# A change to a kernel

A Trainium2 kernel in Tile for eight cores. Each change is traced through the code before it is run; then its result is given, and at the end why.

## The inputs

From the reference program:

~~~python
D_MODEL = 2048
BATCH = 1
SEQ = 512
DEPTH = 2
HEAD_DIM = 128
N_MIX_HEADS = 8
GDN_QK_HEADS = 4
MIX_WIDTH = N_MIX_HEADS * HEAD_DIM
GDN_QK_WIDTH = GDN_QK_HEADS * HEAD_DIM
N_MEM = 256
MEM_HEADS = 4
MEM_WIDTH = MEM_HEADS * HEAD_DIM
CONV_WIDTH = 4
GDN_CHUNK = 64
SB_BLOCK = 128
SB_SUB = 32
PEER_HEADS = 4
PEER_NKEYS = 128
PEER_EXPERTS = PEER_NKEYS * PEER_NKEYS
PEER_QDIM = 256
PEER_HALF = PEER_QDIM // 2
PEER_HALF_TOPK = 16
PEER_TOPK = 8
PEER_BLOCK = 128
N_MIXERS = 2
N_GDN_LAYERS = (DEPTH + 1) // 2
N_SB_LAYERS = DEPTH // 2
DN_ALPHA = (2.0 * DEPTH) ** 0.25
DN_BETA = (8.0 * DEPTH) ** -0.25
LN_EPS = 1e-5
RMS_EPS = 1e-6
GDN_CONV_CH = 2 * GDN_QK_WIDTH + MIX_WIDTH
GDN_IN = 2 * GDN_QK_WIDTH + 2 * MIX_WIDTH + 2 * N_MIX_HEADS + MEM_WIDTH
SB_IN = 3 * MIX_WIDTH + MEM_WIDTH
kernel_name = 'hybrid_gdn_stickbreak_peer_deepnorm'
~~~

The reference program's inputs, by name, type and shape, before any split over the cores:

~~~text
x: bfloat16 [1, 512, 2048]
mem: bfloat16 [1, 256, 2048]
gdn_w_in: bfloat16 [1, 2048, 3600]
gdn_conv: bfloat16 [1, 4, 2048]
gdn_a_log: bfloat16 [1, 8]
gdn_dt_bias: bfloat16 [1, 8]
gdn_onorm: bfloat16 [1, 128]
sb_w_in: bfloat16 [1, 2048, 3584]
mem_w_kv: bfloat16 [2, 2048, 1024]
w_out: bfloat16 [2, 1536, 2048]
ln_mix_g: bfloat16 [2, 2048]
ln_mix_b: bfloat16 [2, 2048]
peer_w_q: bfloat16 [2, 2048, 1024]
peer_keys: bfloat16 [2, 2, 128, 128]
peer_u: bfloat16 [2, 16384, 2048]
peer_v: bfloat16 [2, 16384, 2048]
ln_ffn_g: bfloat16 [2, 2048]
ln_ffn_b: bfloat16 [2, 2048]
~~~

## The kernel

This version passes the check below. Parts that the changes do not touch are left out, as marked.

~~~python
import math
from concourse import mybir
import concourse.bass as bass
from concourse.kernels.custom_comms.mesh import tile_mesh_allgather_device, tile_mesh_alltoall_device
AX = ("core_a", "core_b", "hbm")
ALU = mybir.AluOpType
AF = mybir.ActivationFunctionType
F32 = mybir.dt.float32
BF = mybir.dt.bfloat16
U32 = mybir.dt.uint32
I32 = mybir.dt.int32
P = 128
# ... lines 13 to 18 stand in the diff
        "mem_w_kv": (None, None, AX),
        "mem": (None, AX, None),
        "gdn_a_log": (None, AX),
# ... lines 22 to 25 left out
def kernel(tc, ins, outs):
    nc = tc.nc
    with (
        tc.tile_pool(name="const", bufs=1) as cp,
        tc.tile_pool(name="work", bufs=1) as wp,
        tc.tile_pool(name="psum", bufs=8, space=bass.MemoryType.PSUM) as pp,
    ):
        emit(tc, nc, ins, outs, cp, wp, pp)
def emit(tc, nc, ins, outs, cp, wp, pp):
    X = mybir.AxisListType.X
    nc.scalar.preload_act_table_set("natural_log_exp_and_others")
    def bank(dtype=F32, shape=None):
# ... lines 38 to 44 stand in the diff
    gdn_cm = tc.tile_pool(name="gdn", bufs=1)
    gp = gdn_cm.__enter__()
    ident = cp.tile([P, P], BF, name="ident")
    nc.gpsimd.memset(ident[:], 0.0)
    nc.gpsimd.affine_select(out=ident[:], in_=ident[:], pattern=[[-1, P]], compare_op=ALU.not_equal, fill=1.0, base=0, channel_multiplier=1)
    x_in = ins["x"]
    win = ins["gdn_w_in"]
    w0 = win[0]
    conv = ins["gdn_conv"]
    xt = [slotA([P, 2048]) for _ in range(4)]
    for t in range(4):
        nc.sync.dma_start(out=xt[t][:], in_=x_in[0, t * P:(t + 1) * P, :])
    spid = nc.sync.partition_id()
    sqh = spid // 2
    cw = gp.tile([13, P], BF, name="cw")
    nc.sync.dma_start(out=cw[0:4, :], in_=conv[0, :, bass.ds(sqh * 128, 128)])
    nc.sync.dma_start(out=cw[4:8, :], in_=conv[0, :, bass.ds(sqh * 128 + 512, 128)])
    nc.sync.dma_start(out=cw[8:12, :], in_=conv[0, :, bass.ds(spid * 128 + 1024, 128)])
    wba = gp.tile([P, 16, 32], BF, name="wba")
    nc.vector.memset(wba[:], 0.0)
    nc.scalar.dma_start(out=wba[:, :, 0:16], in_=w0[:, 3072:3088].rearrange("(k p) c -> p k c", p=P))
    nc.scalar.dma_start(out=cw[12:13, :], in_=ins["gdn_onorm"][0:1, :])
    alog = gp.tile([P, 2], BF, name="alog")
    nc.scalar.dma_start(out=alog[:, 0:1], in_=ins["gdn_a_log"][0].partition_broadcast(P))
    nc.scalar.dma_start(out=alog[:, 1:2], in_=ins["gdn_dt_bias"][0].partition_broadcast(P))
    def load_cols(b, src2d, off, ncols):
        nc.sync.dma_start(out=b[:], in_=src2d[:, bass.ds(off, ncols)].rearrange("(k p) c -> p k c", p=P))
        return b
    wk_ = load_cols(slotA([P, 16, 128]), w0, sqh * 128 + 512, 128)
    wq_ = load_cols(slotA([P, 16, 128]), w0, sqh * 128, 128)
    wv_ = load_cols(slotA([P, 16, 128]), w0, spid * 128 + 1024, 128)
    memr = gp.tile([32, 2048], BF, name="Ul")
    nc.scalar.dma_start(out=memr[:], in_=ins["mem"][0, :, :])
    xown = []
# ... lines 79 to 105 stand in the diff
            b = slotB([P, 2, 1024])
            nc.sync.dma_start(out=b[:], in_=ins["peer_w_q"][l, i * 256:(i + 1) * 256, :].rearrange("(k p) c -> p k c", p=P))
            r.append(b)
        return r
    def gconst(name, shape, dtype, pool=cp):
        return pool.tile(shape, dtype, name=name)
# ... lines 112 to 118 left out
    mstr = gconst("mstr", [P, P], BF)
    nc.gpsimd.memset(mstr[:], 0.0)
    nc.gpsimd.affine_select(out=mstr[:], in_=mstr[:], pattern=[[1, P]], compare_op=ALU.is_gt, fill=NEG, base=0, channel_multiplier=-1)
# ... lines 122 to 125 left out
    for n in range(2):
        nc.gpsimd.tensor_copy(id4[:, n, :], ident[:])
# ... lines 128 to 130 left out
    ntri = gconst("ntri", [P, P], BF)
    nc.gpsimd.memset(ntri[:], -1.0)
    nc.gpsimd.affine_select(out=ntri[:], in_=ntri[:], pattern=[[-1, P]], compare_op=ALU.is_ge, fill=0.0, base=0, channel_multiplier=1)
    nones = gconst("nones", [P, P], BF)
    nc.gpsimd.memset(nones[:], -1.0)
    mul01 = gconst("mul01", [P, P], F32)
# ... lines 137 to 140 left out
    epsl = gconst("epsl", [P, 4], F32)
# ... lines 142 to 144 left out
    ppid = nc.tensor.partition_id()
    def evac(i, out, in_):
        if i % 2:
            nc.scalar.copy(out=out, in_=in_)
        else:
            nc.vector.tensor_copy(out, in_)
    man = tc.manual_schedule(engines={mybir.EngineType.PE})
    man.__enter__()
    xT = gp.tile([P, 16, 512], BF, name="xT")
    for t in range(4):
        for g in range(2):
            ps = bank(BF, [P, 8, P])
            for j in range(8):
                nc.tensor.transpose(ps[:, j, :], xt[t][:, (g * 8 + j) * P:(g * 8 + j + 1) * P], ident[:])
            evac(g if t < 3 else 0, xT[:, g * 8:(g + 1) * 8, t * P:(t + 1) * P], ps[:])
    cps = bank(BF, [P, 13])
    nc.tensor.transpose(cps[:], cw[:], ident[0:13, 0:13])
# ... lines 162 to 164 left out
    diag = slotB([P, 12, P])
    for i in [4, 5, 6, 7, 0, 1, 2, 3, 8, 9, 10, 11]:
        nc.gpsimd.tensor_scalar(out=diag[:, i, :], in0=ident[:], scalar1=cwT[:, i:i + 1], scalar2=0.0, op0=ALU.mult, op1=ALU.add)
    mps = bank(BF, [P, 16, 32])
    for j in range(16):
        nc.tensor.transpose(mps[:, j, :], memr[:, bass.DynSlice(j, P, step=16)], ident[0:32, 0:32])
    memTs = gp.tile([P, 16, 32], BF, name="memTs")
    nc.vector.tensor_copy(memTs[:], mps[:])
# ... lines 173 to 181 stand in the diff
            b = slotB([P, 16, P])
# ... lines 183 to 191 stand in the diff
    nc.vector.tensor_tensor(out=hs32[:], in0=hs32[:], in1=ident[:, 96:128], op=ALU.add)
    hs32b = gconst("hs32b", [P, 32], BF)
    nc.vector.tensor_copy(hs32b[:], hs32[:])
    quad = gconst("quad", [P, 4, 32], F32)
    nc.vector.tensor_scalar(out=quad[:], in0=hs32[:].unsqueeze(1).to_broadcast([P, 4, 32]), scalar1=1.0 / 2048, scalar2=None, op0=ALU.mult)
    sel4 = gconst("sel4", [P, 4, 4, 32], BF)
    nc.gpsimd.tensor_copy(sel4[:], ident[:].rearrange("p (q t) -> p q t", q=4).unsqueeze(2).to_broadcast([P, 4, 4, 32]))
# ... lines 199 to 208 left out
    for i in range(4):
        for c in range(4):
            kb = c * 4 + i
            nc.tensor.matmul(ba_ps[c * 32:(c + 1) * 32, :], lhsT=wba[:, kb, :], rhs=xT[:, kb, :], start=(i == 0), stop=(i == 3))
    ba = gp.tile([P, 512], F32, name="KA")
    nc.scalar.copy(out=ba[:], in_=ba_ps[:])
    def proj(w, ps, rng=range(16)):
        for kb in rng:
            nc.tensor.matmul(ps[:], lhsT=w[:, kb, :], rhs=xT[:, kb, :], start=(kb == 0), stop=(kb == 15))
# ... lines 218 to 226 left out
    def padded(ps, i):
        pb = gp.tile([P, 515], BF, name="pb%d" % i)
        nc.gpsimd.memset(pb[:, 0:3], 0.0)
        nc.scalar.copy(out=pb[:, 3:515], in_=ps[:])
# ... lines 231 to 295 left out
        ps = bank()
# ... lines 297 to 306 left out
    r1 = row_bcast(0, mstr)
# ... lines 308 to 313 left out
    nc.vector.tensor_tensor(out=U[:], in0=e1[:], in1=g1[:], op=ALU.mult)
# ... lines 315 to 319 left out
    for l in range(7):
        eng = nc.vector if l < 4 else nc.gpsimd
        eng.tensor_tensor(out=Ul(l), in0=U[:], in1=lmask[:, l:l + 1, :].to_broadcast([P, 4, P]), op=ALU.mult)
    ecol = gp.tile([P, 4, 4], F32, name="ecol")
    nc.gpsimd.tensor_scalar(out=ecol[:, 0, :], in0=spc[:, 4:8], scalar1=-1.0, scalar2=0.0, op0=ALU.mult, op1=ALU.add)
    nc.gpsimd.tensor_copy(ecol[:, 1, :], lc[:, 0:4])
    nc.gpsimd.tensor_tensor(out=ecol[:, 2, :], in0=lc[:, 8:12], in1=gcum, op=ALU.subtract)
    nc.gpsimd.tensor_copy(ecol[:, 3, :], lc[:, 8:12])
    eexp = gp.tile([P, 4, 4], F32, name="eexp")
# ... lines 329 to 340 stand in the diff
            y = bank(F32, [P, 2, P])
            for i in range(2):
                nc.tensor.matmul(y[:, i, :], lhsT=Ul(l)[:, hf * 2 + i, :], rhs=(ident[:] if l == 0 else Pm[hf][:, i, :]), start=True, stop=True)
            z = gp.tile([P, 2, P], BF, name="invz", bufs=4)
            nc.vector.scalar_tensor_tensor(out=z[:], in0=y[:], scalar=-1.0, in1=id4[:], op0=ALU.mult, op1=ALU.add)
            zz.append(z)
        return zz
    def inv_pq(l, zz):
        for hf in range(2):
            z = zz[hf]
            if l == 0:
                Pm[hf] = z
                q0 = gp.tile([P, 2, P], BF, name="invq", bufs=4)
                nc.vector.tensor_tensor(out=q0[:], in0=id4[:], in1=Ul(0)[:, hf * 2:hf * 2 + 2, :], op=ALU.subtract)
                Qm[hf] = q0
                continue
            if l < 6:
# ... lines 358 to 361 left out
                nc.scalar.copy(out=p1[:], in_=pn[:])
# ... lines 363 to 367 left out
            evac(hf, q1[:], qn[:])
            Qm[hf] = q1
    fills = []
    def fill(k=1):
# ... lines 372 to 428 stand in the diff
    env = {}
    def f_sq():
        env["sq"] = silu(cvq)
    def f_qn():
        env["qn"] = normed(env["sq"], 0, SCALE)
# ... lines 434 to 436 left out
    def f_r3():
        env["e2"] = decay(row_bcast(4, minc))
    def f_g2():
        qh_ = env["qn"]
# ... lines 441 to 443 left out
        nc.gpsimd.tensor_tensor(out=eqqg[:, 1], in0=qh_[:], in1=eqqg[:, 0], op=ALU.mult)
        nc.vector.tensor_tensor(out=KA[:, :, 128:256], in0=env["e2"][:], in1=g2[:], op=ALU.mult)
    def f_v(a, b):
        proj(wv_, psv, range(a, b))
    def f_cv():
        pbv = padded(psv, 2)
        env["cvv"] = pbv
    def f_cv2():
        cv = conv(env["cvv"], 2)
        vh = gp.tile([P, 4, P], BF, name="silu2")
        silu(cv, vh[:].rearrange("p a b -> p (a b)"))
        env["vh"] = vh
    zps = bank()
    def f_z(a, b):
        proj(wz_, zps, range(a, b))
    def bc(i):
        return eexp[:, i, :].unsqueeze(2).to_broadcast([P, 4, P])
    def f_tk():
        tk = bank(BF, [P, 4, P])
        for n in range(4):
            nc.tensor.transpose(tk[:, n, :], kh_[:, n, :], ident[:])
        nc.vector.tensor_tensor(out=VK[:, :, 128:256], in0=tk[:], in1=bc(1), op=ALU.mult)
        nc.vector.tensor_tensor(out=KA[:, :, 0:128], in0=tk[:], in1=bc(2), op=ALU.mult)
    def f_tv():
        tv = bank(BF, [P, 4, P])
        for n in range(4):
            nc.tensor.transpose(tv[:, n, :], env["vh"][:, n, :], ident[:])
        nc.vector.tensor_tensor(out=VK[:, :, 0:128], in0=tv[:], in1=bc(0), op=ALU.mult)
    kvmine = gp.tile([P, 2, 256], BF, name="kvmine")
    kvps = {}
    def f_kv(l, c):
        if c == 0:
            kvps[l] = bank(F32, [P, 256])
        ps = kvps[l]
        for kb in range(c * 8, c * 8 + 8):
# ... lines 479 to 495 stand in the diff
        [lambda: f_kv(0, 0)],
        [f_cv2, f_qn],
        [lambda: f_kv(0, 1), f_tk],
# ... lines 499 to 503 left out
        [lambda: f_z(6, 10), lambda: next(ma)],
# ... lines 505 to 513 left out
    silu(zps, z2[:])
    uw = gp.tile([P, 4, 256], BF, name="uw")
    for hf in range(2):
        ps = bank(F32, [P, 2, 256])
        for i in range(2):
            nc.tensor.matmul(ps[:, i, :], lhsT=Qm[hf][:, i, :], rhs=VK[:, hf * 2 + i, :], start=True, stop=True)
        for i in range(2):
            evac(i, uw[:, hf * 2 + i, :], ps[:, i, :])
    GT = gp.tile([P, 4, P], BF, name="pb2")
    AT = gp.tile([P, 4, P], BF, name="silu2")
    ops = bank(F32, [P, 4, P])
    S = [None] * 4
    bps = bank(F32, [P, 3, P])
    xps = {}
    def mk_x(n):
        ps = bank(F32, [P, 256])
        nc.tensor.matmul(ps[:], lhsT=uw[:, n, 128:256], rhs=KA[:, n, :], start=True, stop=True)
        if n < 3:
            nc.vector.scalar_tensor_tensor(out=AT[:, n, :], in0=ident[:], scalar=eexp[:, 3, n:n + 1], in1=ps[:, 0:128], op0=ALU.mult, op1=ALU.subtract)
        nc.vector.tensor_tensor(out=GT[:, n, :], in0=eqqg[:, 1, n, :], in1=ps[:, 128:256], op=ALU.subtract)
    def mk_s(n):
        nc.tensor.matmul(bps[:, n, :], lhsT=KA[:, n, 0:128], rhs=uw[:, n, 0:128], start=True, stop=(n == 0))
        if n > 0:
            nc.tensor.matmul(bps[:, n, :], lhsT=AT[:, n, :], rhs=S[n][:], start=False, stop=True)
        s_ = gp.tile([P, P], BF, name="state", bufs=3)
        nc.scalar.copy(out=s_[:], in_=bps[:, n, :])
        S[n + 1] = s_
    def mk_o(n):
        nc.tensor.matmul(ops[:, n, :], lhsT=uw[:, n, 0:128], rhs=KA[:, n, 128:256], start=True, stop=(n == 0))
        if n > 0:
            nc.tensor.matmul(ops[:, n, :], lhsT=S[n][:], rhs=GT[:, n, :], start=False, stop=True)
# ... lines 545 to 548 left out
    mk_s(1)
    mk_x(3)
    mk_o(1)
# ... lines 552 to 558 stand in the diff
    ofl = ops[:].rearrange("p a b -> p (a b)")
    nc.scalar.activation(osq[:], ofl, AF.Square)
    sps = bank()
    nc.tensor.matmul(sps[:], lhsT=onesb[:], rhs=osq[:], start=True, stop=True)
    ot = gp.tile([P, 512], F32, name="th", bufs=3)
    nc.vector.scalar_tensor_tensor(out=ot[:], in0=z2[:], scalar=onh, in1=ofl, op0=ALU.mult, op1=ALU.mult)
# ... lines 565 to 588 stand in the diff
        return d
# ... lines 590 to 596 stand in the diff
            r.append(t)
        return r
# ... lines 599 to 605 stand in the diff
        nc.scalar.activation(scr[:], r[:], AF.Square, accum_out=m2[:, 1:2])
        yield
        ps = bank(F32, [P, 2])
        nc.tensor.matmul(ps[:], lhsT=quadm, rhs=m2[:], start=True, stop=True)
        mm = wp.tile([P, 2], F32, name="lnmm", bufs=2)
        nc.vector.tensor_copy(mm[:], ps[:])
        var = wp.tile([P, 1], F32, name="lnvar", bufs=2)
        nc.vector.scalar_tensor_tensor(out=var[:], in0=mm[:, 0:1], scalar=mm[:, 0:1], in1=mm[:, 1:2], op0=ALU.mult, op1=ALU.subtract)
        nc.vector.tensor_scalar(out=var[:], in0=var[:], scalar1=-1.0, scalar2=1.0e-5, op0=ALU.mult, op1=ALU.add)
        rs = wp.tile([P, 1], F32, name="lnrs", bufs=2)
        nc.gpsimd.tensor_tensor(out=rs[:], in0=var[:], in1=epsl[:, 2:3], op=ALU.pow)
        nc.vector.scalar_tensor_tensor(out=r[:], in0=r[:], scalar=mm[:, 0:1], in1=g[:], op0=ALU.subtract, op1=ALU.mult)
        yield
        xo = wp.tile([P, 512], BF, name="xres", bufs=4)
        nc.vector.scalar_tensor_tensor(out=xo[:], in0=r[:], scalar=rs[:], in1=b[:], op0=ALU.mult, op1=ALU.add)
        res.append(xo)
    def warm(n):
# ... lines 623 to 636 stand in the diff
            q, j = kb // 4, kb % 4
            for h in range(4):
                nc.tensor.matmul(qp[h * 32:(h + 1) * 32, :], lhsT=xTo[:, j, q, :], rhs=wpq[kb // 2][:, kb % 2, h * 256:(h + 1) * 256], start=(kb == 0), stop=(kb == 15))
        yield
        qs = wp.tile([P, 2, P], BF, name="pq", bufs=2)
        nc.vector.tensor_copy(qs[:].rearrange("p a b -> p (a b)"), qp[:])
        tp = bank(BF, [P, 2, P])
        for j in range(2):
            nc.tensor.transpose(tp[:, j, :], qs[:, j, :], ident[:])
        yield
        qT = wp.tile([P, 2, P], BF, name="pqT", bufs=2)
        nc.vector.tensor_copy(qT[:], tp[:])
# ... lines 649 to 651 left out
        yield
# ... lines 653 to 677 left out
        nc.vector.tensor_tensor(out=oh4, in0=oh4, in1=sif[:].unsqueeze(2).to_broadcast([P, 2, 8, 8]), op=ALU.mult)
        e2 = wp.tile([P, 2, 8], F32, name="e2s", bufs=2)
        nc.vector.tensor_reduce(out=e2[:].rearrange("p a b -> p (a b)"), in_=oh[:], axis=X, op=ALU.add)
        ef = wp.tile([P, 8], F32, name="ef", bufs=2)
# ... lines 682 to 688 stand in the diff
            nc.scalar.copy(out=xd[:, q, :], in_=ps[:])
        nmx = wp.tile([P, 1], F32, name="nmx", bufs=2)
        nc.vector.tensor_scalar(out=nmx[:], in0=cv[:, 0:1], scalar1=-1.0, scalar2=None, op0=ALU.mult)
        ge = wp.tile([P, 8], F32, name="ge", bufs=2)
        gs = wp.tile([P, 1], F32, name="gs", bufs=2)
        nc.scalar.activation(ge[:], cv[:], AF.Exp, bias=nmx[:], accum_out=gs[:])
# ... lines 695 to 704 stand in the diff
    def peer_dots(us, xd, hd):
        xdf = xd[:].rearrange("p a b -> p (a b)")
        for s in range(8):
            j1 = wp.tile([P, 2048], BF, name="junk", bufs=2)
            if s % 4 == 2:
                nc.vector.tensor_tensor_reduce(out=j1[:], in0=us[s][:], in1=xdf, scale=1.0, scalar=0.0, op0=ALU.mult, op1=ALU.add, accum_out=hd[:, s:s + 1])
            else:
                nc.vector.tensor_tensor(out=j1[:], in0=us[s][:], in1=xdf, op=ALU.mult)
                nc.scalar.activation(j1[:], j1[:], AF.Identity, accum_out=hd[:, s:s + 1])
            yield
    def peer_act(hd, ge):
        act = wp.tile([P, 8], F32, name="pact", bufs=2)
        nc.scalar.activation(act[:], hd[:], AF.Gelu)
        nc.vector.tensor_tensor(out=act[:], in0=act[:], in1=ge[:], op=ALU.mult)
        dg = wp.tile([P, 8, 32], BF, name="dg", bufs=2)
        nc.vector.tensor_tensor(out=dg[:], in0=hs32b[:].unsqueeze(1).to_broadcast([P, 8, 32]), in1=act[:].unsqueeze(2).to_broadcast([P, 8, 32]), op=ALU.mult)
        return dg
    def peer_sum(dg, vs):
        po = bank()
        for s in range(8):
# ... lines 725 to 750 stand in the diff
    ET = mybir.EngineType
    ALL = {ET.PE, ET.DVE, ET.Activation, ET.Pool}
    def run(gen, fills=()):
# ... lines 754 to 858 stand in the diff
            nc.vector.tensor_tensor(out=a[:], in0=zps[j][:, 0:N[j]], in1=a[:], op=ALU.max)
# ... lines 860 to 908 stand in the diff
~~~

## The check

Each version is built for the chip and then run in the instruction-level simulator with its race detector on. The run must end, and the outputs must be finite and agree with the reference within bounds. A version can fail by a data race, a semaphore race, a deadlock, NaN or inf, wrong values, a read of memory that it has not written, or a refusal by the build. The simulator fills memory that was never written with NaN and refuses most reads of bytes that still belong to an earlier tile. Tile gives a tile its slot at its first write; tiles of one tag take their slots in the order in which the code first writes them, while other ready work may be reordered; a deadlock over slots is found when the kernel is built.

## Change 1, to the kernel above

~~~diff
--- before.py
+++ after.py
@@ -13,6 +13,7 @@
 RG = [list(range(8))]
 ALPHA = 4.0 ** 0.25
 NEG = -1.0e30
+NSA, NSG = 11, 3
 SCALE = 128.0 ** -0.5
 def input_shard_spec():
     return {
@@ -38,7 +39,7 @@
         n = 512 if dtype == F32 else 1024
         return pp.tile(shape or [P, n], dtype, name="bank")
     def slotA(shape, dtype=BF):
-        return wp.tile(shape, dtype, name="sa", bufs=12)
+        return wp.tile(shape, dtype, name="sa", bufs=NSA)
     def slotB(shape, dtype=BF):
         return wp.tile(shape, dtype, name="sb", bufs=8)
     probe0 = cp.tile([1, 32], BF, name="probe0")
@@ -79,27 +80,15 @@
     for H in range(2):
         b = wp.tile([P, 512], BF, name="xres", bufs=4)
         for q in range(4):
-            nc.sync.dma_start(out=b[q * 32:(q + 1) * 32, :], in_=x_in[0, bass.ds(spid * 64 + H * 32, 32), q * 512:(q + 1) * 512])
+            nc.sync.dma_start(out=b[q * 32:(q + 1) * 32, :], in_=x_in[0, bass.ds(spid * 32 + H * 256, 32), q * 512:(q + 1) * 512])
         xown.append(b)
     lnp = cp.tile([32, 512], BF, name="lnp")
     for i, nm in enumerate(["ln_mix_g", "ln_mix_b", "ln_ffn_g", "ln_ffn_b"]):
         nc.sync.dma_start(out=lnp[i * 8:(i + 1) * 8, :], in_=ins[nm][:, :].rearrange("l (h f) -> (l h) f", h=4))
     keys = gp.tile([P, 2, 2, P], BF, name="keys")
     nc.sync.dma_start(out=keys[:], in_=ins["peer_keys"][:, :, :, :].rearrange("l p n c -> n l p c"))
-    def load_wqm(src, off, mk):
-        r = []
-        for i in range(4):
-            b = mk(i)
-            nc.sync.dma_start(out=b[:], in_=src[i * 512:(i + 1) * 512, off:off + 512].rearrange("(k p) c -> p k c", p=P))
-            r.append(b)
-        return r
-    def load_wout(l, rng):
-        r = []
-        for i in rng:
-            b = slotA([P, 2048])
-            nc.sync.dma_start(out=b[:], in_=ins["w_out"][l, i * P:(i + 1) * P, :])
-            r.append(b)
-        return r
+    def load_wout(l, b):
+        return load_cols(b, ins["w_out"][l], spid * 256, 256)
     def load_wpq(l, rng):
         r = []
         for i in rng:
@@ -173,9 +162,7 @@
     memT = gp.tile([P, 8, 16, 32], BF, name="memT")
     tile_mesh_allgather_device(tc, memT[:].rearrange("p r k m -> p r (k m)"), memTs[:].rearrange("p k m -> p (k m)"), "R p f -> S p R f", replica_groups=RG)
     gpid = nc.gpsimd.partition_id()
-    xo64 = slotB([P, 16, 64])
-    nc.gpsimd.tensor_copy(xo64[:], xT[:, :, bass.ds(gpid * 64, 64)])
-    pr0 = nc.sync.dma_start(out=probe0[:], in_=xo64[0:1, 0, 0:32])
+    pr0 = nc.sync.dma_start(out=probe0[:], in_=xT[0:1, 15, 480:512])
     with tc.issue_after(pr0.ins):
         wkv = []
         for l in range(2):
@@ -183,9 +170,9 @@
             nc.sync.dma_start(out=b[:], in_=ins["mem_w_kv"][l].rearrange("(p k) c -> p k c", p=P))
             wkv.append(b)
         wz_ = load_cols(slotA([P, 16, 128]), w0, spid * 128 + 2048, 128)
-        wqm0 = load_wqm(w0, 3088, lambda i: slotB([P, 4, 512]))
-        wout0 = load_wout(0, range(12))
-        wpq0 = load_wpq(0, range(3))
+        wqm0 = load_cols(slotA([P, 16, P]), w0, sqh * 128 + 3088, 128)
+        wout0 = load_wout(0, wp.tile([P, 12, 256], BF, name="wout0"))
+        wpq0 = load_wpq(0, range(5))
     hs32 = gconst("hs32", [P, 32], F32)
     nc.vector.tensor_tensor(out=hs32[:], in0=ident[:, 0:32], in1=ident[:, 32:64], op=ALU.add)
     nc.vector.tensor_tensor(out=hs32[:], in0=hs32[:], in1=ident[:, 64:96], op=ALU.add)
@@ -329,12 +316,6 @@
     nc.scalar.activation(eexp[:], ecol[:], AF.Exp)
     Pm = [None, None]
     Qm = [None, None]
-    def qm_mm(ps, lhs, wqm, rng):
-        for kb in rng:
-            for c in range(2):
-                for H in range(2):
-                    o = c * 64 + H * 32
-                    nc.tensor.matmul(ps[o:o + 32, :], lhsT=lhs(H, kb), rhs=wqm[kb // 4][:, kb % 4, c * 256:(c + 1) * 256], start=(kb == 0), stop=(kb == 15))
     def inv_y(l):
         zz = []
         for hf in range(2):
@@ -372,57 +353,49 @@
         for _ in range(k):
             if fills:
                 fills.pop(0)()
-    def mem_attention(ps, l, res):
-        qm = wp.tile([P, 256], BF, name="qm", bufs=1)
-        nc.scalar.copy(out=qm[:], in_=ps[:])
-        tp = bank(BF, [P, 2, P])
-        for j in range(2):
-            nc.tensor.transpose(tp[:, j, :], qm[:, j * P:(j + 1) * P], ident[:])
-        qmT = wp.tile([P, 2, P], BF, name="qmT", bufs=1)
-        nc.scalar.copy(out=qmT[:], in_=tp[:])
-        yield
-        sp = bank(F32, [P, 2, 256])
-        for j in range(2):
-            for hh in range(2):
-                nc.tensor.matmul(sp[hh * 64:(hh + 1) * 64, j, :], lhsT=qmT[:, j, hh * 64:(hh + 1) * 64], rhs=kvall[:, hh * 2 + j, l, :], start=True, stop=True)
-        mx = wp.tile([P, 2], F32, name="mmx", bufs=1)
+    kmv = cp.tile([P, 2, 2, 256], BF, name="kmv")
+    vmem = cp.tile([P, 2, 2, P], BF, name="vmem")
+    def mem_attention(ps, l, dst):
+        nh = len(dst)
+        qmT = wp.tile([P, nh, P], BF, name="qmT", bufs=1)
+        nc.scalar.copy(out=qmT[:], in_=ps[:])
+        yield
+        sp = bank(F32, [P, nh, 256])
+        for j in range(nh):
+            nc.tensor.matmul(sp[:, j, :], lhsT=qmT[:, j, :], rhs=kmv[:, 0, l, :], start=True, stop=True)
+        mx = wp.tile([P, nh], F32, name="mmx", bufs=1)
         nc.vector.tensor_reduce(out=mx[:], in_=sp[:], axis=X, op=ALU.max)
         nc.vector.tensor_scalar(out=mx[:], in0=mx[:], scalar1=-SCALE, scalar2=None, op0=ALU.mult)
         yield
-        pe = wp.tile([P, 2, 256], F32, name="mpe", bufs=1)
-        sm = wp.tile([P, 2], F32, name="msm", bufs=1)
-        for j in range(2):
+        pe = wp.tile([P, nh, 256], F32, name="mpe", bufs=1)
+        sm = wp.tile([P, nh], F32, name="msm", bufs=1)
+        for j in range(nh):
             nc.scalar.activation(pe[:, j, :], sp[:, j, :], AF.Exp, bias=mx[:, j:j + 1], scale=SCALE, accum_out=sm[:, j:j + 1])
         yield
         nc.vector.reciprocal(sm[:], sm[:])
-        pb = wp.tile([P, 2, 256], BF, name="mpb", bufs=1)
-        for j in range(2):
+        pb = wp.tile([P, nh, 256], BF, name="mpb", bufs=1)
+        for j in range(nh):
             nc.vector.tensor_scalar(out=pb[:, j, :], in0=pe[:, j, :], scalar1=sm[:, j:j + 1], scalar2=None, op0=ALU.mult)
         yield
-        tq = bank(BF, [P, 2, 2, P])
+        tq = bank(BF, [P, 2, nh, P])
         for mt in range(2):
-            for j in range(2):
+            for j in range(nh):
                 nc.tensor.transpose(tq[:, mt, j, :], pb[:, j, mt * P:(mt + 1) * P], ident[:])
-        pT = wp.tile([P, 2, 2, P], BF, name="mpT", bufs=1)
+        pT = wp.tile([P, 2, nh, P], BF, name="mpT", bufs=1)
         nc.scalar.copy(out=pT[:], in_=tq[:])
         yield
-        op = bank(F32, [P, 4, 64])
-        for h in range(4):
-            hh, j = h // 2, h % 2
+        op = bank(F32, [P, nh, P])
+        for mt in range(2):
+            nc.tensor.matmul(op[:], lhsT=vmem[:, l, mt, :], rhs=pT[:, mt], start=(mt == 0), stop=(mt == 1))
+        for j in range(nh):
+            nc.vector.tensor_copy(dst[j][:, 256:384], op[:, j, :])
+        yield
+    def f_vmem():
+        ps = bank(BF, [P, 2, 2, P])
+        for l in range(2):
             for mt in range(2):
-                nc.tensor.matmul(op[:, h, :], lhsT=vmem[:, l, mt, h, :], rhs=pT[:, mt, j, hh * 64:(hh + 1) * 64], start=(mt == 0), stop=(mt == 1))
-        om = wp.tile([P, 4, 64], BF, name="om", bufs=1)
-        nc.vector.tensor_copy(om[:], op[:])
-        res.append(om)
-        yield
-    kvall = cp.tile([P, 8, 2, 256], BF, name="kvall")
-    vmem = cp.tile([P, 2, 2, 4, P], BF, name="vmem")
-    def f_vmem(l):
-        ps = bank(BF, [P, 2, 4, P])
-        for mt in range(2):
-            for h in range(4):
-                nc.tensor.transpose(ps[:, mt, h, :], kvall[:, 4 + h, l, mt * P:(mt + 1) * P], ident[:])
-        evac(l, vmem[:, l], ps[:])
+                nc.tensor.transpose(ps[:, l, mt, :], kmv[:, 1, l, mt * P:(mt + 1) * P], ident[:])
+        nc.scalar.copy(out=vmem[:], in_=ps[:])
     eqqg = gp.tile([P, 2, 4, P], F32, name="eqqg")
     KA = gp.tile([P, 4, 256], BF, name="KA")
     VK = gp.tile([P, 4, 256], BF, name="VK")
@@ -479,17 +452,22 @@
             nc.tensor.matmul(ps[:], lhsT=wkv[l][:, kb, :], rhs=memT[:, :, kb, :], start=(kb == 0), stop=(kb == 15))
         if c == 1:
             evac(1, kvmine[:, l, :], ps[:])
-    qmp = bank(F32, [P, 256])
+    qmp = bank(F32, [P, 2, P])
+    xT4 = xT[:].rearrange("p k (h s) -> p k h s", h=2)
+    ptp = (ppid % 2) * 128
     def f_qm(a, b):
-        qm_mm(qmp, lambda H, kb: xo64[:, kb, H * 32:(H + 1) * 32], wqm0, range(a, b))
+        for kb in range(a, b):
+            nc.tensor.matmul(qmp[:], lhsT=wqm0[:, kb, :], rhs=xT4[:, kb, :, bass.ds(ptp, 128)], start=(kb == 0), stop=(kb == 15))
+    comb0 = [wp.tile([P, 384], BF, name="comb", bufs=2) for _ in range(2)]
     z2 = gp.tile([P, 512], F32, name="z2")
     zz = inv_y(0)
     inv_pq(0, zz)
     proj(wv_, psv, range(9, 12))
-    om0 = []
-    ma = mem_attention(qmp, 0, om0)
+    ma = mem_attention(qmp, 0, comb0)
     def f_ag():
+        kvall = gp.tile([P, 8, 2, 256], BF, name="memT")
         tile_mesh_allgather_device(tc, kvall[:], kvmine[:], "R p l m -> S p R l m", replica_groups=RG)
+        nc.gpsimd.tensor_copy(kmv[:].rearrange("p v l m -> p v (l m)"), kvall[:].rearrange("p (v h) l m -> p v h (l m)", v=2)[:, :, bass.ds(gpid // 2, 1), :].squeeze(2))
     plan = [
         [lambda: f_v(12, 16), f_sq],
         [f_cv, f_r3],
@@ -552,7 +530,7 @@
     mk_s(2)
     mk_o(2)
     mk_o(3)
-    f_vmem(0)
+    f_vmem()
     next(ma)
     next(ma)
     osq = gp.tile([P, 512], BF, name="pb0")
@@ -565,24 +543,23 @@
     rst = gp.tile([P, 512], F32, name="th", bufs=3)
     nc.scalar.activation(rst[:], sps[:], AF.Ln, bias=epsl[:, 1:2], scale=1.0 / 128)
     nc.scalar.activation(rst[:], rst[:], AF.Exp, scale=-0.5)
-    oT = wp.tile([P, 8, 64], BF, name="oT", bufs=1)
-    nc.vector.tensor_tensor(out=oT[:].rearrange("p a b -> p (a b)"), in0=ot[:], in1=rst[:], op=ALU.mult)
     next(ma)
     next(ma)
-    next(ma)
-    om = om0[0]
-    f_vmem(1)
+    for H in range(2):
+        nc.vector.tensor_tensor(out=comb0[H][:, 0:256], in0=ot[:, H * 256:(H + 1) * 256], in1=rst[:, H * 256:(H + 1) * 256], op=ALU.mult)
+    wpq0 += load_wpq(0, range(5, 8))
     man.__exit__(None, None, None)
     keyT = cp.tile([P, 2, 2, P], BF, name="keyT")
     kps = bank(BF, [P, 4, P])
     for i in range(4):
         nc.tensor.transpose(kps[:, i, :], keys[:, i // 2, i % 2, :], ident[:])
     nc.vector.tensor_copy(keyT[:].rearrange("c l p n -> c (l p) n"), kps[:])
+    st = {"n": 0}
     def own_transpose(src):
         ps = bank(BF, [P, 4, P])
         for j in range(4):
             nc.tensor.transpose(ps[:, j, :], src[:, j * P:(j + 1) * P], ident[:])
-        d = wp.tile([P, 4, 4, 32], BF, name="xTo", bufs=4)
+        d = st["lp"].tile([P, 4, 4, 32], BF, name="xTo", bufs=4)
         dv = d[:].rearrange("p j q t -> p j (q t)")
         nc.scalar.copy(out=dv[:, 0:2, :], in_=ps[:, 0:2, :])
         nc.vector.tensor_copy(dv[:, 2:4, :], ps[:, 2:4, :])
@@ -590,7 +567,7 @@
     def ln_params(i, l):
         r = []
         for w in (i, i + 1):
-            t = wp.tile([P, 512], BF, name="lnp%d" % (w % 2), bufs=2)
+            t = st["lp"].tile([P, 512], BF, name="lnp%d" % (w % 2), bufs=2)
             ps = bank()
             nc.tensor.matmul(ps[:], lhsT=selh[:, w * 2 + l].rearrange("p a b -> p (a b)"), rhs=lnp[:], start=True, stop=True)
             nc.scalar.copy(out=t[:], in_=ps[:])
@@ -599,7 +576,7 @@
     quadm = quad[:].rearrange("p a b -> p (a b)")
     def layernorm(xres, y, gb, res):
         g, b = gb
-        r = wp.tile([P, 512], F32, name="lnr_", bufs=1)
+        r = st["lp"].tile([P, 512], F32, name="lnr_", bufs=1)
         m2 = wp.tile([P, 2], F32, name="lnm2", bufs=2)
         nc.vector.scalar_tensor_tensor(out=r[:], in0=xres[:], scalar=ALPHA, in1=y[:], op0=ALU.mult, op1=ALU.add, accum_out=m2[:, 0:1])
         scr = bank()
@@ -623,14 +600,29 @@
         ps = bank()
         for i in range(n):
             nc.tensor.matmul(ps[:], lhsT=ident[:], rhs=sel4[:].rearrange("p a b c -> p (a b c)"), start=True, stop=True)
-    def out_proj(ps, oall, om, w, H, a, b):
-        for kb in (list(range(8, 12)) + list(range(8)))[a:b]:
-            l = (om[:, kb - 8, :] if kb >= 8 else oall[:, kb, :])[:, H * 32:(H + 1) * 32]
+    def out_proj(comb, w):
+        call = wp.tile([P, 8, 384], BF, name="call", bufs=2)
+        tile_mesh_allgather_device(tc, call[:], comb[:], "R p f -> S p R f", replica_groups=RG)
+        yield
+        yT = wp.tile([P, 8, 2, 32], BF, name="yT", bufs=2)
+        for cb in range(2):
+            ps = bank(F32, [P, 8, 32])
+            for kb in range(12):
+                rhs = call[:, kb, 0:256] if kb < 8 else call[:, 2 * (kb - 8):2 * (kb - 8) + 2, 256:384]
+                nc.tensor.matmul(ps[:].rearrange("p a b -> p (a b)"), lhsT=w[:, kb, cb * P:(cb + 1) * P], rhs=rhs, start=(kb == 0), stop=(kb == 11))
+            evac(cb + 1, yT[:, :, cb, :], ps[:])
+        yr = wp.tile([P, 8, 64], BF, name="yr", bufs=2)
+        tile_mesh_alltoall_device(tc, yr[:], yT[:].rearrange("p r c t -> p r (c t)"), replica_groups=RG)
+        yield
+        ys = bank()
+        for j in range(4):
             for q in range(4):
-                nc.tensor.matmul(ps[q * 32:(q + 1) * 32, :], lhsT=l, rhs=w[kb][:, q * 512:(q + 1) * 512], start=(kb == 8), stop=(kb == 7))
+                kb = q * 4 + j
+                nc.tensor.matmul(ys[q * 32:(q + 1) * 32, j * P:(j + 1) * P], lhsT=yr[:, kb // 2, (kb % 2) * 32:(kb % 2) * 32 + 32], rhs=ident[:], start=True, stop=True)
+        yield ys
     u_rows = ins["peer_u"][:, :, :].rearrange("l e d -> (l e) d")
     v_rows = ins["peer_v"][:, :, :].rearrange("l e d -> (l e) d")
-    def peer_route(xo, wpq, l, st, res):
+    def peer_route(xo, wpq, l, res):
         xTo = own_transpose(xo)
         qp = bank(F32, [P, 256])
         for kb in range(16):
@@ -682,7 +674,7 @@
         nc.vector.tensor_scalar(out=ef[:], in0=e2[:, 0, :], scalar1=128.0, scalar2=float(l * 16384), op0=ALU.mult, op1=ALU.add)
         idx = wp.tile([P, 8], U32, name="idx", bufs=2)
         nc.vector.tensor_tensor(out=idx[:], in0=ef[:], in1=e2[:, 1, :], op=ALU.add)
-        xd = st["lp"].tile([P, 4, 512], BF, name="xa", bufs=2)
+        xd = st["lp"].tile([P, 4, 512], BF, name="xd", bufs=2)
         for q in range(4):
             ps = bank()
             nc.tensor.matmul(ps[:], lhsT=sel4[:, q].rearrange("p a b -> p (a b)"), rhs=xo[:], start=True, stop=True)
@@ -695,10 +687,15 @@
         nc.vector.reciprocal(gs[:], gs[:])
         nc.vector.tensor_scalar(out=ge[:], in0=ge[:], scalar1=gs[:], scalar2=None, op0=ALU.mult)
         res.append((idx, ge, xd))
-    def gather(rows, idx, rng, slot):
+    def slotG():
+        st["n"] += 1
+        if st["n"] % (NSA + NSG) < NSA:
+            return slotA([P, 2048])
+        return st["lp"].tile([P, 2048], BF, name="sg", bufs=NSG)
+    def gather(rows, idx, rng):
         vs = []
         for s in rng:
-            v = slot([P, 2048])
+            v = slotG()
             nc.gpsimd.indirect_dma_start(v[:], None, rows, bass.IndirectOffsetOnAxis(ap=idx[:, s:s + 1], axis=0))
             vs.append(v)
         return vs
@@ -725,26 +722,21 @@
             for q in range(4):
                 nc.tensor.matmul(po[q * 32:(q + 1) * 32, :], lhsT=dg[:, s, :], rhs=vs[s][:, q * 512:(q + 1) * 512], start=(s == 0), stop=(s == 7))
         return po
-    oall = wp.tile([P, 8, 64], BF, name="oall", bufs=1)
-    tile_mesh_alltoall_device(tc, oall[:], oT[:], replica_groups=RG)
-    pr1 = nc.sync.dma_start(out=probe0[:], in_=oT[0:1, 0, 0:32])
-    with tc.issue_after(pr1.ins):
-        wpq0 += load_wpq(0, range(3, 8))
     gdn_cm.__exit__(None, None, None)
     with tc.tile_pool(name="late", bufs=1, reuse_waits="tile") as lp:
+        st["lp"] = lp
         layers(tc, nc, ins, outs, dict(locals()))
 def layers(tc, nc, ins, outs, env):
-    (lp, wp, bank, slotA, slotB, oall, om, wout0, wpq0, xown, ident, mstr, ntri, nones, mul01, epsl,
-     load_cols, load_wqm, load_wout, load_wpq, spid, out_proj, ln_params, layernorm, own_transpose,
-     peer_route, gather, u_rows, v_rows, peer_act, peer_sum, mem_attention, qm_mm, peer_dots, warm) = [env[k] for k in (
-        "lp wp bank slotA slotB oall om wout0 wpq0 xown ident mstr ntri nones mul01 epsl "
-        "load_cols load_wqm load_wout load_wpq spid out_proj ln_params layernorm own_transpose "
-        "peer_route gather u_rows v_rows peer_act peer_sum mem_attention qm_mm peer_dots warm").split()]
-    st = {"lp": lp}
+    (lp, wp, bank, ppid, spid, comb0, wout0, wpq0, xown, ident, mstr, ntri, nones, epsl,
+     load_cols, load_wout, load_wpq, out_proj, ln_params, layernorm, own_transpose,
+     peer_route, gather, u_rows, v_rows, peer_act, peer_sum, mem_attention, peer_dots, warm) = [env[k] for k in (
+        "lp wp bank ppid spid comb0 wout0 wpq0 xown ident mstr ntri nones epsl "
+        "load_cols load_wout load_wpq out_proj ln_params layernorm own_transpose "
+        "peer_route gather u_rows v_rows peer_act peer_sum mem_attention peer_dots warm").split()]
     w1 = ins["sb_w_in"][0]
-    with tc.issue_after(env["pr1"].ins):
-        wsb = [load_cols(lp.tile([P, 16, 128], BF, name="wsb%d" % i), w1, spid * 128 + 1024 * i, 128) for i in range(3)]
-        wqm1 = load_wqm(w1, 3072, lambda i: lp.tile([P, 4, 512], BF, name="wqm1%d" % i))
+    wsb = [load_cols(lp.tile([P, 16, 128], BF, name="wsb%d" % i), w1, spid * 128 + 1024 * i, 128) for i in range(3)]
+    wqm1 = load_cols(lp.tile([P, 16, 128], BF, name="wqm1"), w1, (spid // 2) * 128 + 3072, 128)
+    wout1 = load_wout(1, lp.tile([P, 12, 256], BF, name="wout1"))
     probe = lp.tile([1, 64], BF, name="probe")
     def gate(src):
         return tc.issue_after(nc.sync.dma_start(out=probe[:, 0:32], in_=src).ins)
@@ -754,105 +746,49 @@
         for _ in gen:
             if fills:
                 next(fills, None)
-    def mix_and_peer(xr, oall, om, wout, wpq, l, each):
-        with tc.manual_schedule(engines=ALL):
-            ys = [bank(), bank()]
-            out_proj(ys[0], oall, om, wout, 0, 0, 12)
-            gb = ln_params(0, l)
-            out_proj(ys[1], oall, om, wout, 1, 0, 5)
-            xs, rt = [], []
-            hda = wp.tile([P, 8], F32, name="hd", bufs=2)
-            hdb = wp.tile([P, 8], F32, name="hd", bufs=2)
-            g = layernorm(xr[0], ys[0], gb, xs)
-            next(g)
-            next(g)
-            out_proj(ys[1], oall, om, wout, 1, 5, 12)
-            warm(2)
-            run(g)
-            run(peer_route(xs[0], wpq, l, st, rt))
-            gb2 = ln_params(2, l)
-            idx, ge, xd = rt[0]
-            ua = gather(u_rows, idx, range(3), slotA)
-            run(layernorm(xr[1], ys[1], gb, xs))
-            ua += gather(u_rows, idx, range(3, 8), slotA)
-            va = gather(v_rows, idx, range(4), slotA)
-            da = peer_dots(ua, xd, hda)
-            run(peer_route(xs[1], wpq, l, st, rt), da)
-            nc.scalar.preload_act_table_set("gelu_and_others")
-            idxb, geb, xdb = rt[1]
-            va += gather(v_rows, idx, range(4, 8), slotB)
-            ub = gather(u_rows, idxb, range(8), slotA)
-            run(da)
-            dg = peer_act(hda, ge)
-            vb = gather(v_rows, idxb, range(2), slotB)
-            db = peer_dots(ub, xdb, hdb)
-            x2a = []
-            po = peer_sum(dg, va)
-            run(layernorm(xs[0], po, gb2, x2a), db)
-            each(0, x2a[0])
-            vb += gather(v_rows, idxb, range(2, 8), slotB)
-            run(db)
-            dg = peer_act(hdb, geb)
-            nc.scalar.preload_act_table_set("natural_log_exp_and_others")
-            each(2, None)
-            po = peer_sum(dg, vb)
-            x2b = []
-            run(layernorm(xs[1], po, gb2, x2b))
-            each(1, x2b[0])
-            each(3, vb[7])
-    x2, xTo, xas, pqkv, wout1, wpq1 = [], [], [], [], [], []
-    def proj1(H, which=(0, 1, 2)):
-        if H == 0:
-            pqkv.extend(bank(F32, [P, 8, 2, 32]) for _ in range(3))
-        for i in which:
-            for kb in range(16):
-                q, j = kb // 4, kb % 4
-                nc.tensor.matmul(pqkv[i][:, :, H, :], lhsT=wsb[i][:, kb, :], rhs=xas[H][:, :, j, q, :], start=(kb == 0), stop=(kb == 15))
-    om1 = []
-    def share(step, x):
-        if step < 2:
-            x2.append(x)
-            t = own_transpose(x)
-            xTo.append(t)
-            xa = lp.tile([P, 8, 4, 4, 32], BF, name="xa", bufs=2)
-            tile_mesh_allgather_device(tc, xa[:].rearrange("p r j q t -> p r (j q t)"), t[:].rearrange("p j q t -> p (j q t)"), "R p f -> S p R f", replica_groups=RG)
-            xas.append(xa)
-        elif step == 2:
-            proj1(0)
-        else:
-            with gate(x[0:1, 0:32]):
-                wout1.extend(load_wout(1, range(3)))
-            with gate(xTo[1][0:1, 0, 0, :]):
-                wout1.extend(load_wout(1, range(3, 12)))
-                wpq1.extend(load_wpq(1, range(3)))
-            qmp = bank(F32, [P, 256])
-            qm_mm(qmp, lambda H, kb: xTo[H][:, kb % 4, kb // 4, :], wqm1, range(16))
-            ma = mem_attention(qmp, 1, om1)
-            next(ma)
-            warm(4)
-            proj1(1, (0, 1))
-            stick_breaking(ma)
-    def stick_breaking(ma):
-        qT1 = lp.tile([P, 512], BF, name="qT1")
-        kT1 = lp.tile([P, 512], BF, name="kT1")
-        vT1 = lp.tile([P, 512], BF, name="vT1")
-        fl = [p[:].rearrange("p r h t -> p (r h t)") for p in pqkv]
-        nc.scalar.activation(qT1[:], fl[0], AF.Copy, scale=SCALE)
-        nc.vector.tensor_copy(kT1[:, 256:512], fl[1][:, 256:512])
-        nc.scalar.copy(out=kT1[:, 0:256], in_=fl[1][:, 0:256])
-        N = [512 - 128 * j for j in range(4)]
-        J = [3, 2, 1, 0]
+    ptp = (ppid % 2) * 4
+    qT1 = lp.tile([P, 512], BF, name="qT1")
+    kT1 = lp.tile([P, 512], BF, name="kT1")
+    v1 = lp.tile([P, 4, P], BF, name="v1")
+    ov = outs[0][0, :, :].rearrange("(h r t) f -> t r h f", h=2, t=32)
+    def gather_x(x):
+        t = own_transpose(x)
+        xa = lp.tile([P, 8, 4, 4, 32], BF, name="xa", bufs=1)
+        tile_mesh_allgather_device(tc, xa[:].rearrange("p r j q t -> p r (j q t)"), t[:].rearrange("p j q t -> p (j q t)"), "R p f -> S p R f", replica_groups=RG)
+        return xa
+    def proj1(H, xa, w):
+        ps = bank(F32, [P, 8, 32])
+        for kb in range(16):
+            nc.tensor.matmul(ps[:], lhsT=w[:, kb, :], rhs=xa[:, :, kb % 4, kb // 4, :], start=(kb == 0), stop=(kb == 15))
+        return ps[:].rearrange("p r t -> p (r t)")
+    def mixer1(H, xa, comb):
+        c0 = H * 256
+        pk = proj1(H, xa, wsb[1])
+        nc.vector.tensor_copy(kT1[:, c0:c0 + 256], pk)
+        pq = proj1(H, xa, wsb[0])
+        nc.scalar.activation(qT1[:, c0:c0 + 256], pq, AF.Copy, scale=SCALE)
+        yield
+        pv = proj1(H, xa, wsb[2])
+        vT1 = lp.tile([P, 256], BF, name="vT1")
+        J = [1, 0] if H == 0 else [3, 2, 1, 0]
+        lo = {j: max(j * P, c0) for j in J}
+        N = {j: c0 + 256 - lo[j] for j in J}
         zps, aa, shi, slo, att = {}, {}, {}, {}, {}
         for j in J:
             zps[j] = bank()
-            nc.tensor.matmul(zps[j][:, 0:N[j]], lhsT=kT1[:, j * P:(j + 1) * P], rhs=qT1[:, j * P:512], start=True, stop=True)
-            nc.tensor.matmul(zps[j][:, 0:128], lhsT=ident[:], rhs=mstr[:], start=False, stop=False, skip_group_check=True)
+            diag = j * P >= c0
+            nc.tensor.matmul(zps[j][:, 0:N[j]], lhsT=kT1[:, j * P:(j + 1) * P], rhs=qT1[:, lo[j]:c0 + 256], start=True, stop=True)
+            if diag:
+                nc.tensor.matmul(zps[j][:, 0:128], lhsT=ident[:], rhs=mstr[:], start=False, stop=False, skip_group_check=True)
         for j in J:
             aa[j] = lp.tile([P, N[j]], F32, name="sba%d" % j)
             nc.vector.tensor_scalar(out=aa[j][:], in0=zps[j][:, 0:N[j]], scalar1=40.0, scalar2=None, op0=ALU.min)
             nc.scalar.activation(aa[j][:], aa[j][:], AF.Exp)
-        next(ma)
-        proj1(1, (2,))
+        nc.scalar.copy(out=vT1[:], in_=pv)
+        pm = bank(F32, [P, 4, 32])
+        for kb in range(16):
+            nc.tensor.matmul(pm[:], lhsT=wqm1[:, kb, :], rhs=xa[:, bass.ds(ptp, 4), kb % 4, kb // 4, :], start=(kb == 0), stop=(kb == 15))
+        yield
         for j in J:
             a = aa[j]
             nc.scalar.activation(a[:], a[:], AF.Ln, bias=epsl[:, 3:4])
@@ -860,49 +796,132 @@
             shi[j] = lp.tile([P, N[j]], BF, name="shi%d" % j)
             slo[j] = lp.tile([P, N[j]], BF, name="slo%d" % j)
             nc.vector.tensor_copy(shi[j][:], a[:])
-            eng = nc.gpsimd if j in (1, 2) else nc.vector
-            eng.tensor_tensor(out=slo[j][:], in0=a[:], in1=shi[j][:], op=ALU.subtract)
+            nc.vector.tensor_tensor(out=slo[j][:], in0=a[:], in1=shi[j][:], op=ALU.subtract)
+        ma = mem_attention(pm, 1, [comb])
         next(ma)
-        nc.vector.tensor_copy(vT1[:], fl[2])
-        vtp = bank(BF, [P, 4, P])
-        v1 = lp.tile([P, 4, P], BF, name="v1")
+        vtp = bank(BF, [P, 2, P])
+        for i in range(2):
+            nc.tensor.transpose(vtp[:, i, :], vT1[:, i * P:(i + 1) * P], ident[:])
+        next(ma)
+        yield
         for j in J:
             z = zps[j]
-            for jj in range(3, j, -1):
-                o = (jj - j) * 128
+            for jj in J:
+                if jj <= j:
+                    break
+                o = lo[jj] - lo[j]
                 for part in (shi, slo):
                     nc.tensor.matmul(z[:, o:N[j]], lhsT=nones[:], rhs=part[jj][:], start=False, stop=False, skip_group_check=True)
             nc.tensor.matmul(z[:, 0:N[j]], lhsT=ntri[:], rhs=shi[j][:], start=False, stop=False, skip_group_check=True)
             nc.tensor.matmul(z[:, 0:N[j]], lhsT=ntri[:], rhs=slo[j][:], start=False, stop=True, skip_group_check=True)
             att[j] = lp.tile([P, N[j]], BF, name="att%d" % j)
             nc.scalar.activation(att[j][:], z[:, 0:N[j]], AF.Exp)
-        for j in range(4):
-            nc.tensor.transpose(vtp[:, j, :], vT1[:, j * P:(j + 1) * P], ident[:])
-        nc.vector.tensor_copy(v1[:], vtp[:])
-        next(ma)
-        ops = bank()
-        for j in range(4):
-            nc.tensor.matmul(ops[:, 128 * j:512], lhsT=v1[:, j, :], rhs=att[j][:], start=(j == 0), stop=(j == 3))
-        oT = wp.tile([P, 8, 64], BF, name="oT", bufs=1)
-        ofl = oT[:].rearrange("p a b -> p (a b)")
-        nc.vector.tensor_copy(ofl[:, 0:256], ops[:, 0:256])
-        nc.scalar.copy(out=ofl[:, 256:512], in_=ops[:, 256:512])
+        nc.vector.tensor_copy(v1[:, 2 * H:2 * H + 2, :], vtp[:])
         next(ma)
         next(ma)
-        st["oT"] = oT
-    mix_and_peer(xown, oall, om, wout0, wpq0, 0, share)
-    oall1 = wp.tile([P, 8, 64], BF, name="oall", bufs=1)
-    tile_mesh_alltoall_device(tc, oall1[:], st["oT"][:], replica_groups=RG)
-    with gate(st["oT"][0:1, 0, 0:32]):
-        wpq1 += load_wpq(1, range(3, 8))
-    ov = outs[0][0, :, :].rearrange("(r h t) f -> t r h f", h=2, t=32)
-    def finish(step, x):
-        if step >= 2:
-            return
+        yield
+        next(ma)
+        ops = bank(F32, [P, 256])
+        for j in reversed(J):
+            nc.tensor.matmul(ops[:, lo[j] - c0:256], lhsT=v1[:, j, :], rhs=att[j][:], start=(j == 0), stop=(j == J[0]))
+        nc.scalar.copy(out=comb[:, 0:256], in_=ops[:])
+        next(ma)
+        yield
+    def finish(x, H):
         for c in range(2):
-            fin = lp.tile([P, 8, 256], BF, name="fin", bufs=2)
+            fin = wp.tile([P, 8, 256], BF, name="sa", bufs=NSA)
             tile_mesh_allgather_device(tc, fin[:], x[:, c * 256:(c + 1) * 256], "R p f -> S p R f", replica_groups=RG)
             for q in range(4):
                 f0 = q * 512 + c * 256
-                nc.sync.dma_start(out=ov[:, :, step, f0:f0 + 256], in_=fin[q * 32:(q + 1) * 32, :, :])
-    mix_and_peer(x2, oall1, om1[0], wout1, wpq1, 1, finish)
+                nc.sync.dma_start(out=ov[:, :, H, f0:f0 + 256], in_=fin[q * 32:(q + 1) * 32, :, :])
+    def hd():
+        return wp.tile([P, 8], F32, name="hd", bufs=2)
+    GELU, EXP = "gelu_and_others", "natural_log_exp_and_others"
+    with tc.manual_schedule(engines=ALL):
+        oA, oB = out_proj(comb0[0], wout0), out_proj(comb0[1], wout0)
+        next(oA)
+        next(oB)
+        next(oA)
+        gb = ln_params(0, 0)
+        next(oB)
+        yA = next(oA)
+        xs, rt, x2, ts = [], [], [], []
+        run(layernorm(xown[0], yA, gb, xs))
+        yB = next(oB)
+        run(peer_route(xs[0], wpq0, 0, rt))
+        gb2 = ln_params(2, 0)
+        idx, ge, xd = rt[0]
+        ua = gather(u_rows, idx, range(3))
+        run(layernorm(xown[1], yB, gb, xs))
+        ua += gather(u_rows, idx, range(3, 8))
+        va = gather(v_rows, idx, range(4))
+        hda, hdb = hd(), hd()
+        da = peer_dots(ua, xd, hda)
+        run(peer_route(xs[1], wpq0, 0, rt), da)
+        idxb, geb, xdb = rt[1]
+        nc.scalar.preload_act_table_set(GELU)
+        va += gather(v_rows, idx, range(4, 8))
+        run(da)
+        dg = peer_act(hda, ge)
+        nc.scalar.preload_act_table_set(EXP)
+        ub = gather(u_rows, idxb, range(5))
+        db = peer_dots(ub, xdb, hdb)
+        po = peer_sum(dg, va)
+        run(layernorm(xs[0], po, gb2, x2), db)
+        xa = gather_x(x2[0])
+        next(db, None)
+        ub += gather(u_rows, idxb, range(5, 8))
+        vb = gather(v_rows, idxb, range(4))
+        comb1 = [wp.tile([P, 384], BF, name="comb", bufs=2) for _ in range(2)]
+        run(mixer1(0, xa, comb1[0]), db)
+        oA = out_proj(comb1[0], wout1)
+        next(oA)
+        vb += gather(v_rows, idxb, range(4, 8))
+        run(db)
+        nc.scalar.preload_act_table_set(GELU)
+        dg = peer_act(hdb, geb)
+        nc.scalar.preload_act_table_set(EXP)
+        with gate(vb[7][0:1, 0:32]):
+            wpq1 = load_wpq(1, range(8))
+        next(oA)
+        po = peer_sum(dg, vb)
+        gb1 = ln_params(0, 1)
+        run(layernorm(xs[1], po, gb2, x2))
+        xa = gather_x(x2[1])
+        yA = next(oA)
+        xs1, rt = [], []
+        run(layernorm(x2[0], yA, gb1, xs1))
+        run(peer_route(xs1[0], wpq1, 1, rt))
+        gb2 = ln_params(2, 1)
+        idx, ge, xd = rt[0]
+        ua = gather(u_rows, idx, range(8))
+        va = gather(v_rows, idx, range(4))
+        hda, hdb = hd(), hd()
+        da = peer_dots(ua, xd, hda)
+        run(mixer1(1, xa, comb1[1]), da)
+        oB = out_proj(comb1[1], wout1)
+        next(oB)
+        va += gather(v_rows, idx, range(4, 8))
+        run(da)
+        nc.scalar.preload_act_table_set(GELU)
+        dg = peer_act(hda, ge)
+        nc.scalar.preload_act_table_set(EXP)
+        next(oB)
+        yB = next(oB)
+        run(layernorm(x2[1], yB, gb1, xs1))
+        run(peer_route(xs1[1], wpq1, 1, rt))
+        idxb, geb, xdb = rt[1]
+        ub = gather(u_rows, idxb, range(6))
+        po = peer_sum(dg, va)
+        nc.scalar.preload_act_table_set(GELU)
+        x3 = []
+        db = peer_dots(ub, xdb, hdb)
+        run(layernorm(xs1[0], po, gb2, x3), db)
+        ub += gather(u_rows, idxb, range(6, 8))
+        vb = gather(v_rows, idxb, range(8))
+        finish(x3[0], 0)
+        run(db)
+        dg = peer_act(hdb, geb)
+        po = peer_sum(dg, vb)
+        run(layernorm(xs1[1], po, gb2, x3))
+        finish(x3[1], 1)
~~~

### Trace

**Step 1. The diff in order.**
- `NSA, NSG = 11, 3`; tag `sa` goes from 12 to 11 buffers.
- `xown` rows become `spid * 32 + H * 256`.
- `load_wqm` goes; `load_wout` becomes a 256-column load.
- `xo64` goes; `pr0` now reads `xT[0:1, 15, 480:512]`.
- `wqm0` is one `sa` tile, `wout0` one tile `[P, 12, 256]`, and `wpq0` starts with five `sb` tiles.
- `mem_attention` writes into `dst[j][:, 256:384]`. `kmv` is new, `vmem` shrinks to `[P, 2, 2, P]`, and `kvall` takes the `memT` tag.
- `qmp` is `[P, 2, P]`; `comb0` is two tiles of tag `comb`, `[P, 384]`.
- The tail of the GDN part drops `oT`, one `next(ma)` and `om`, and writes `comb0[H][:, 0:256]`.
- `xTo`, `lnp*`, `lnr_` move to `st["lp"]`; `slotG` alternates tags `sa` and `sg`.
- `out_proj` becomes a generator with an allgather and an alltoall.
- `layers` is rewritten around `mixer1`, `finish` and a flat schedule.

**Step 2. Tag `sb`.** The first writes are `diag`, two `wkv`, then `wpq0[0..4]`: 1 + 2 + 5 = 8, the buffer count. `load_wpq(0, range(5, 8))` reuses `diag`, `wkv[0]` and `wkv[1]`. Their last readers are the convolution and `f_kv`, both written before it. The later `wpq1` tiles wait for readers in `peer_route(xs[1], wpq0, ...)`, also earlier. No cycle arises.

**Step 3. Tags `sa` and `sg`.** Before the gathers, `sa` holds `xt` 4, `wk_`, `wq_`, `wv_`, `wz_`, `wqm0`: 9. In `slotG`, n = 1 to 10 give `sa`, 11 to 13 give `sg`, 14 to 24 give `sa`. From n = 15 on, tile n reuses tile n − 14.
- First trips: n = 1, 2 take free slots; n = 3 reuses `xt[0]`; n = 14 reuses `wz_`.
- Middle: n = 15 (`va[6]`) reuses `ua[0]`, n = 24 (`ub[7]`) reuses `va[1]`, whose `peer_sum` is written earlier. n = 31 reuses `ub[0]`.
- Last: n = 63, 64 reuse `ub[0]`, `ub[1]` of layer 1. The first `finish` then needs `ub[2]`, `ub[3]`.

Could a gather wait on a dot written after it? Possibly for `ub[2]` or `ub[3]`, but `peer_dots` runs on `nc.vector` and `nc.scalar` and needs only gathers already issued. A wait on GpSimd there does not hold its own producer.

**Step 4. `kvall` on `memT`'s slot.** `memT` is 8·16·32 = 4096 elements and `kvall` 8·2·256 = 4096, so the sizes agree. `kvall` is gathered from `kvmine`, which follows the `f_kv` matmuls that read `memT`. Ranks 0 to 3 hold K heads and 4 to 7 V heads, so `(v h)` with h = `gpid // 2` selects the right pair. The copy is SBUF to SBUF on GpSimd, which is legal; the Trainium skill's PSUM page bars that engine only from PSUM.

**Step 5. Query and attention shapes.** `wqm0` starts at column 3088 = 1024 + 1024 + 1024 + 16. `qmp` receives 2·128 fp32 columns, and `xT4[:, kb, :, ds(ptp, 128)]` is `[P, 2, 128]`. `sp` is 2·256 fp32 = 2 KiB, one bank. `op` is `[P, 2, 128]`, fed by `vmem[:, l, mt, :]` with memory slots on partitions. These are consistent.

**Step 6. How often is the layer-0 `ma` advanced?** The new generator's yields come after:
1. the `qmT` copy,
2. `mx`,
3. the exponentials,
4. `pb`,
5. `pT`,
6. `op` and `nc.vector.tensor_copy(dst[j][:, 256:384], op[:, j, :])`.

The write into `comb0` therefore runs only on the sixth `next`. Printed advances are one in the plan, `lambda: next(ma)`; two after `f_vmem()`; and two after `rst`. That is five.

**Step 7. Could left-out plan lines hold a sixth?** The old generator also had six yields, and `res.append(om)` ran just before the last. The old tail read `om = om0[0]`, so at least six advances had happened. A seventh plain `next(ma)` would have raised `StopIteration`, so the passing version makes exactly six. The printed ones already total 1 + 2 + 3 = 6. The unprinted lines, which do not change, thus hold no further plain advance. The diff deletes one of the three and adds none for layer 0.

`mixer1` serves as a comparison: it calls `next(ma)` once after creation, once after the `vtp` transposes, twice after `v1`, once before `ops` and once after. That makes six, so layer 1 is complete.

**Step 8. What follows from five.** After the last advance the layer-0 generator stands at the yield behind `nc.scalar.copy(out=pT[:], in_=tq[:])`. The two `op` matmuls and the copies to columns 256:384 are never emitted. Does something else write them? The only other write into `comb0` is `nc.vector.tensor_tensor(out=comb0[H][:, 0:256], ...)`. `ma` in `layers` is a new generator on `comb1`, and `ma` of `emit` is not among the unpacked names.

**Step 9. Who reads them.** `out_proj(comb0[0], wout0)` is the first call in `layers`. It runs `tile_mesh_allgather_device(tc, call[:], comb[:], ...)` over all 384 columns. Then for kb = 8 to 11, rhs is `call[:, 2 * (kb - 8):2 * (kb - 8) + 2, 256:384]`. At kb = 8 that is the unwritten columns of ranks 0 and 1; at kb = 11, of ranks 6 and 7. The tile has its slot through the write to 0:256, so the allgather goes ahead on bytes nobody wrote. They hold the NaN fill, and the accumulation in `ps` becomes NaN for every token.

**Step 10. Remaining places.** In `mixer1(1)` the banks are `pk`, `pq`, `pv`, four `zps` and `pm`: eight. `sp`, `vtp` and `tq` then reuse `pk`, `pq` and `pv`, all evacuated earlier. `xa` has one buffer, and its second write follows the readers in `mixer1(0)`. `st["lp"]` is set before `layers` is called. In `ys`, each strip is a single finished matmul, so the clearing of has-written bits that the skill's PSUM page describes costs nothing. `x_in` row `spid * 32 + H * 256` matches the output view `(h r t)`.

**Step 11. Weighing.** No refusal or cycle appears in the printed lines before the first `out_proj`. The missing sixth advance is certain on every schedule. The forecast is a read of `comb0` columns 256:384 that were never written, met at the first allgather; NaN in the projection would be its consequence, so the neighbouring class is E.

Verdict before the run: it reads memory that it has not written, or goes out of bounds (chance of passing: 5 in 100).

### Result

The version read memory that it had not written, or went out of bounds.

~~~text
concourse.bass_interp.WorkerFailure: Worker process crashed during simulation: 1 (exit code 1), 2 (exit code 1), 3 (exit code 1), 4 (exit code 1), 5 (exit code 1), 6 (exit code 1), 7 (exit code 1)
Worker 1 raised RuntimeError: Attempt to read data for sbuf tensor comb_562 (id: 87) accessed memory that's partially uninitialized
(The other workers' errors are in this exception's `raised`, and on stderr.)
~~~

## Trying a fix

Steps 6 to 9 found this fault. Worker 1's `comb_562` is a `comb` tile, partially uninitialized in columns 256:384. A repair must supply the sixth `next(ma)` in the tail of `emit`. `mixer1` makes all six advances, so that place needs none.

~~~diff
--- before.py
+++ after.py
@@ -546,4 +546,5 @@
     next(ma)
     next(ma)
+    next(ma)
     for H in range(2):
         nc.vector.tensor_tensor(out=comb0[H][:, 0:256], in0=ot[:, H * 256:(H + 1) * 256], in1=rst[:, H * 256:(H + 1) * 256], op=ALU.mult)
~~~

The sixth advance emits the `op` matmuls and both copies into columns 256:384, so each `comb0` tile is whole before its allgather. It stops at the last yield, so no `StopIteration` arises. It adds one bank, whose slot comes after `pT` and whose readers are these copies. The main risk is a second fault in the rewritten `layers`, which has not run past the first `out_proj`: a race around the reused `sa` slots, or wrong values. Chance of passing: 70 in 100.

The patched version passed the check.

The added `next(ma)` cures the fault: the run confirms that the sixth advance fills columns 256:384 before the allgather reads them, with outputs within bounds, though the patched version was not run on a chip. The forecast's risk of a second fault in `layers` did not come true. The patch gives up no part of the change but the dropped `next(ma)`. It rests on no left-out line beyond the count in step 7.

## Why change 1 failed

The deciding rule is in the code: a generator runs only as far as it is advanced, so a write that stands between its last two yields is not even emitted until the last advance. The kernel before the change was protected by its third `next(ma)` after `rst`, without which `om = om0[0]` would have failed on an empty list.

A chip would be harmed too (not run): the code feeds columns 256:384 into the projection as `rhs`, so stale bytes would replace the memory attention.

The trace in hindsight. The forecast was right. Steps 6 to 8 decided it.

Step 9 is false in "is the first call in `layers`": `wsb = [load_cols(...` and several others come before it, and the body runs only at `next(oA)`. Its "the allgather goes ahead on bytes nobody wrote" did not hold in the run either: the simulator refused the read, so the NaN in `ps` was never reached. Step 10 also lists `sp` before `vtp`: the `vtp` transposes stand before the second `next(ma)` of `mixer1`, which writes `sp`, so `vtp` is written first. Nothing turns on it, since both come after the copies out of `pk`, `pq` and `pv`.

Step 7 covered left-out plan lines by sound inference, and the one-line repair confirms its count. Step 3 closed the wait on `ub[2]` and `ub[3]` without quoting a line; step 2 leaned on unprinted readers. The patched version contains the same slot use and passes, so no deadlock over those slots was found.

To carry over. When a diff changes a generator that the caller advances by hand, recount its yields against every `next`, and check which yield follows the write that a later reader needs.
